# A change to a kernel

A Trainium2 kernel in Tile. Each change is traced through the code before it is run; then its result is given, and at the end why.

## The inputs

From the reference program:

~~~python
D_MODEL = 1024
BATCH = 1
SEQ = 512
DEPTH = 2
DEC_BATCH = 8
DEC_SEQ = 4
PAST_LEN = 4096
PAGE_SIZE = 128
N_MEM = 256
EPS = 1e-6
N_BRANCH = 3
BRANCH_W = D_MODEL // 2
POOL_WINDOWS = (2, 4, 8, 16)
POOL_GROUPS = len(POOL_WINDOWS)
POOL_GW = BRANCH_W // POOL_GROUPS
POOL_BUF = max(POOL_WINDOWS) - 1
DN_HEADS = 4
DN_HD = BRANCH_W // DN_HEADS
DN_CONV = 4
DN_CHUNK = 64
XA_HEADS = 4
XA_HD = BRANCH_W // XA_HEADS
PEER_HEADS = 8
PEER_NKEYS = 128
PEER_N = PEER_NKEYS * PEER_NKEYS
PEER_QD = 256
PEER_HALF = PEER_QD // 2
PEER_TOPK = 16
PEER_BLOCK = 128
OFF_POOL = 0
OFF_Q = OFF_POOL + BRANCH_W
OFF_Z = OFF_Q + 3 * BRANCH_W
OFF_BETA = OFF_Z + BRANCH_W
OFF_ALPHA = OFF_BETA + DN_HEADS
OFF_XQ = OFF_ALPHA + DN_HEADS
OFF_GATE = OFF_XQ + BRANCH_W
IN_COLS = OFF_GATE + N_BRANCH * D_MODEL
kernel_name = 'hybrid_pool_delta_peer_step'
~~~

The reference program's inputs, by name, type and shape:

~~~text
x_prompt: float32 [1, 512, 1024]
x_sample: float32 [8, 4, 1024]
state_pool: float32 [2, 8, 15, 512]
state_conv: float32 [2, 8, 3, 1536]
state_delta: float32 [2, 8, 4, 128, 128]
cache_mem_k: float32 [2, 8, 256, 4, 128]
cache_mem_v: float32 [2, 8, 256, 4, 128]
mem_prompt: float32 [1, 256, 1024]
g_mix: float32 [2, 1024]
w_in: float32 [2, 1024, 6152]
w_conv: float32 [2, 4, 1536]
a_log: float32 [2, 4]
dt_bias: float32 [2, 4]
g_dn_out: float32 [2, 128]
w_pool_grp: float32 [2, 4, 128, 128]
pool_scale: float32 [2, 512]
g_mem: float32 [2, 1024]
w_mem_kv: float32 [2, 1024, 1024]
w_branch: float32 [2, 3, 512, 1024]
w_o: float32 [2, 1024, 1024]
g_ffn: float32 [2, 1024]
w_peer_q: float32 [2, 1024, 2048]
peer_subkeys: float32 [2, 8, 2, 128, 128]
peer_u: float32 [2, 16384, 1024]
peer_v: float32 [2, 16384, 1024]
g_final: float32 [1024]
~~~

## The kernel

This version passes the check below. Parts that the changes do not touch are left out, as marked.

~~~python
import math
from contextlib import ExitStack
import numpy as np
import concourse.bass as bass
import concourse.tile as tile
from concourse import mybir
F32 = mybir.dt.float32
F32R = mybir.dt.float32r
F16 = mybir.dt.float16
U32 = mybir.dt.uint32
AF = mybir.ActivationFunctionType
OP = mybir.AluOpType
AX = mybir.AxisListType
P = 128
L = 2
D = 1024
NK = D // P
TP = 512
TS = 32
N = TP + TS
HN = N // 2
NB = 8
DT_ = 4
BW = 512
H = 4
HD = 128
NMEM = 256
EPS = 1e-6
WINS = (2, 4, 8, 16)
CHUNK = 64
PH = 8
NKEY = 128
TOPK = 16
LEVELS = (1, 2, 4, 8, 16, 32)
# ... lines 35 to 37 left out
NEG = -1e30
# ... lines 39 to 43 left out
OHT = 8
# ... lines 45 to 48 left out
KJ = KEEP * GA
GR = 4
APRE = 96
ROWPRE = 120
ROWSTEP = 2.5
RDONE = 6
PRE = 8
XAT = 20
LASTRUNS = ((2, 0), (1, 0), (2, 1), (0, 0), (1, 1), (0, 1))
LASTORDER = (2, 1, 0)
HERE0 = 2
HEREN = 2
# ... lines 61 to 67 stand in the diff
        self.tc, self.nc, self.a, self.es = tc, tc.nc, a, es
        self.dbg = dbg
        self.build()
    def show(self, name, ap):
        if self.dbg is not None and name in self.dbg:
            self.nc.sync.dma_start(self.a["dbg_" + name], ap)
    def pool(self, name, es=None, **kw):
        kw.setdefault("bufs", 1)
        if kw.get("space") is None:
            kw["reuse_waits"] = "tile"
        return (es or self.es).enter_context(self.tc.tile_pool(name=name, **kw))
    def split(self, hi, lo, src):
        self.nc.scalar.copy(hi, src)
        self.nc.vector.tensor_sub(lo, src, hi.bitcast(F32))
    def weights(self, src, n=1024, wr=None):
        nc = self.nc
        if wr is None:
# ... lines 85 to 90 left out
    def mm3(self, outs, wh, wl, xs, nk):
        nc = self.nc
        q = 0
        for k in range(nk):
            for w, part in ((wh, 0), (wh, 1), (wl, 0)):
                for o, x in zip(outs, xs):
                    nc.tensor.matmul(o, w[:, k * P:(k + 1) * P], x[part][:, k], start=(q == 0), stop=(q == 3 * nk - 1))
                q += 1
    @staticmethod
# ... lines 100 to 105 left out
    def rsqrt(self, pool, v, shape, np_=P):
# ... lines 107 to 110 left out
        if shape[1] == 1:
            nc.vector.scalar_tensor_tensor(t, v, y, y, op0=OP.mult, op1=OP.mult)
# ... lines 113 to 115 left out
        nc.vector.tensor_scalar(t, t, -0.5, 1.5, op0=OP.mult, op1=OP.add)
        nc.vector.tensor_mul(y, y, t)
        return y
    def rms(self, pool, xs, np_, junk):
# ... lines 120 to 123 left out
        for q, x in enumerate(xs):
# ... lines 125 to 128 left out
        nc.vector.tensor_scalar(v, ss[:, 0:1], 1.0 / D, EPS, op0=OP.mult, op1=OP.add)
        if n == 2:
            nc.vector.scalar_tensor_tensor(v, ss[:, 1:2], 1.0 / D, v, op0=OP.mult, op1=OP.add)
        return self.rsqrt(pool, v, [P, 1], np_)
    def rownorm(self, pool, xs, np_, g, h=None):
        if h is None:
# ... lines 135 to 143 left out
    def to_feat(self, h, np_, which, put):
        for s in range(2):
            pt = self.bank(which).rearrange("p (k t) -> p k t", k=4)[:, :, :np_]
# ... lines 147 to 157 left out
        ps = self.mm.tile([P, 2, 512], F32, name="mm")
# ... lines 159 to 161 left out
    def two(ap):
        return ap.rearrange("p (s t) -> p s t", s=2)
    def bank(self, which=0):
        if which == 2:
            self.turn ^= 1
            which = self.turn
        return self.banks[which].tile([P, 512], F32, name="sm")
    def build(self):
# ... lines 170 to 178 left out
        self.ident = kc[:, 0:P]
        self.sel = kc[:, P:]
        self.ones = cp.tile([P, 1], F32, name="ones")
        nc.vector.memset(self.ones, 1.0)
        self.vec = cp.tile([P, L, C_ALL], F32, name="vec")
        self.io = cp.tile([P, P, 2], F16, name="io")
        self.io16 = cp.tile([P, TOPK], F16, name="io16")
        self.rows = cp.tile([P, 2, 8], F16, name="rows")
# ... lines 187 to 189 left out
        self.kd = [self.dp.tile([P, H, NMEM], F32, name=f"kd{l}") for l in range(L)]
# ... lines 191 to 228 left out
    def mixer(self, l):
        nc, a = self.nc, self.a
        with ExitStack() as es:
            mx = self.pool("mx", es)
            self.cm = mx.tile([P, M_ALL, P], F32, name="cm")
            nc.sync.dma_start(self.cm, a["cmat"])
            new_br = lambda: (mx.tile([P, 4, N], F32R, name="brh"), mx.tile([P, 4, N], F32R, name="brl"))
            self.cols = mx.tile([P, 10, 17], F32, name="cols")
            self.rs = mx.tile([P, 34], F32, name="rs")
            self.qkv = mx.tile([P, 12, N], F32, name="qkv")
# ... lines 239 to 241 left out
            with ExitStack() as es2:
                at, cv, pp = (self.pool(n, es2) for n in ("at", "cv", "pp"))
# ... lines 244 to 246 left out
            with ExitStack() as es2:
                self.sgp = self.pool("sgp", es2, side="right")
                es3 = ExitStack()
                dl = self.pool("dl", es3)
# ... lines 251 to 277 left out
    def out_proj(self, l, pool, sink):
        nc = self.nc
        for grp in ((2, 3, 4), (0, 1)):
            ps = {}
            for i in grp:
                if i == 2:
                    ps[i] = [self.bank(1) for _ in range(2)]
# ... lines 285 to 287 left out
            for k in range(NK):
                wh, wl = self.weights(self.a["w_o"][l, k])
                for i in grp:
                    np_ = TILE[i]
                    c = slice(i * P, i * P + np_)
                    for q, (m, w) in enumerate(((self.mh, wh), (self.mh, wl), (self.ml, wh))):
# ... lines 294 to 304 left out
    def gate(self, l, n, dt):
        pg = self.inproj(l, CT_GATE + n * 8 + dt)
        sg = self.sgp.tile([P, N], F32, name="sg", bufs=2)
        self.nc.scalar.activation(self.two(sg), pg[:, :, :HN], AF.Sigmoid)
        return sg
    def branch(self, l, n, br, first, gates=None, done=None):
        nc = self.nc
        for dt in range(NK):
            if gates is None:
# ... lines 314 to 318 left out
            pb = self.mm.tile([P, 2, 512], F32, name="mm")
            self.mmh(pb, wh, wl, *br, 4)
            if first:
                nc.vector.tensor_mul(self.two(self.merged[:, dt]), pb[:, :, :HN], self.two(sg))
            else:
                nc.vector.tensor_mul(self.two(sg), pb[:, :, :HN], self.two(sg))
                nc.vector.tensor_add(self.merged[:, dt], self.merged[:, dt], sg)
            if done is not None:
                done(dt)
    def conv_part(self, l, cv):
        nc, a = self.nc, self.a
        vec = self.vec[:, l]
# ... lines 331 to 337 left out
        nc.sync.dma_start(wb, a["w_ba"][l])
        self.split(wbh, wbl, wb)
        ba = cv.tile([P, 2, 17], F32, name="ba")
        pw = self.mm.tile([P, 2, 512], F32, name="mm")[0:8]
        q = 0
        for k in range(NK):
            for x, w in ((self.hh, wbh), (self.hh, wbl), (self.hl, wbh)):
                for s in range(2):
                    nc.tensor.matmul(pw[:, s, :HN], w[:, k], x[:, k, s * HN:(s + 1) * HN],
                                     start=(q == 0), stop=(q == 3 * NK - 1))
                q += 1
# ... lines 349 to 360 stand in the diff
        for ct in list(range(CT_K, CT_V)) + list(range(0, CT_K)) + list(range(CT_V, CT_POOL)):
            ps = self.inproj(l, ct)
            cx = cv.tile([P, 3 + N], F32, name="cx", bufs=2)
            nc.gpsimd.memset(cx[:, 0:3], 0.0)
            nc.scalar.copy(self.two(cx[:, 3:3 + N]), ps[:, :, :HN])
            cs = cv.tile([P, NB, 7], F32, name="cs", bufs=2)
            nc.gpsimd.tensor_copy(cs[:, :, 0:3], st[:, ct])
            nc.gpsimd.tensor_copy(cs[:, :, 3:7], cx[:, 3 + TP:3 + N].rearrange("p (b t) -> p b t", b=NB))
            nc.gpsimd.tensor_copy(np_[:, ct], cx[:, TP:TP + 3])
            nc.gpsimd.tensor_copy(ns[:, ct], cs[:, :, 4:7])
            y = cv.tile([P, N], F32, name="cy", bufs=2)
            for dst, src in ((y[:, :TP], lambda j: cx[:, j:j + TP]),
                             (y[:, TP:].rearrange("p (b t) -> p b t", b=NB), lambda j: cs[:, :, j:j + DT_])):
                for j in range(4):
                    w = vec[:, C_CONV + ct * 4 + j:C_CONV + ct * 4 + j + 1]
                    if j == 0:
                        nc.vector.tensor_scalar(dst, src(0), w, None, op0=OP.mult)
                    else:
                        nc.vector.scalar_tensor_tensor(dst, src(j), w, dst, op0=OP.mult, op1=OP.add)
            nc.scalar.activation(self.qkv[:, ct], y, AF.Silu)
# ... lines 381 to 390 stand in the diff
        nc.vector.tensor_scalar(v, psq[:, :34], EPS, None, op0=OP.add)
        y = self.rsqrt(cv, v, [P, 34])
        nc.vector.tensor_copy(self.rs, y)
        nc.vector.tensor_scalar(self.rs[:, 0:16], y[:, 0:16], HD ** -0.5, None, op0=OP.mult)
        nc.vector.tensor_scalar(self.rs[:, 32:33], y[:, 32:33], HD ** -0.5, None, op0=OP.mult)
        nc.sync.dma_start(a["nconv_p"][l], np_)
        nc.sync.dma_start(a["nconv_s"][l], ns)
    def gates_small(self, l, cv, ba, vec):
        nc = self.nc
        c = self.cols
        t = [cv.tile([P, 17], F32, name=f"gs{i}") for i in range(5)]
        x, e, s, s2, p = t
        nc.scalar.activation(c[:, 0], ba[:, 0], AF.Sigmoid)
        nc.vector.tensor_add(x, ba[:, 1], vec[:, C_DTB:C_DTB + 17])
        nc.vector.scalar_tensor_tensor(e, x, -1.0, x, op0=OP.mult, op1=OP.max)
        nc.scalar.activation(e, e, AF.Exp, scale=-1.0)
        nc.vector.tensor_scalar(s, e, 2.0, None, op0=OP.add)
# ... lines 408 to 410 left out
        nc.vector.tensor_scalar(p, s2, 1.0 / 15, None, op0=OP.mult)
        for d in (13, 11, 9, 7, 5, 3):
            nc.vector.scalar_tensor_tensor(p, p, 1.0 / d, s2, op0=OP.add, op1=OP.mult)
        nc.vector.scalar_tensor_tensor(p, p, 1.0, s, op0=OP.add, op1=OP.mult)
        nc.vector.tensor_scalar(x, x, 0.0, None, op0=OP.max)
        nc.vector.scalar_tensor_tensor(x, p, 2.0, x, op0=OP.mult, op1=OP.add)
        nc.scalar.activation(e, vec[:, C_ALOG:C_ALOG + 17], AF.Exp)
        nc.vector.scalar_tensor_tensor(c[:, 1], x, -1.0, e, op0=OP.mult, op1=OP.mult)
        pc = self.bank()
        cm = self.cm
        for o, (m64, m4) in ((0, (M_T64, M_T4)), (17, (M_B64, M_B4))):
            nc.tensor.matmul(pc[:, o:o + 16], cm[:, m64], c[:, 1, 0:16], start=True, stop=True)
            nc.tensor.matmul(pc[:, o + 16:o + 17], cm[:, m4], c[:, 1, 16:17], start=True, stop=True)
        nc.vector.tensor_copy(c[:, 2:4].rearrange("p a b -> p (a b)"), pc[:, :34])
        nc.scalar.activation(c[:, 4], c[:, 2], AF.Exp)
        nc.vector.tensor_sub(c[:, 5], c[:, 3], c[:, 2])
        nc.scalar.activation(c[:, 5], c[:, 5], AF.Exp)
        nc.vector.tensor_mul(c[:, 6], c[:, 0], c[:, 4])
    def mem_feats(self, mp, l, mem):
# ... lines 430 to 434 left out
        for i in range(2):
            h = mp.tile([P, D], F32, name="m_h", bufs=2)
            if l == 0:
                r = mp.tile([P, 1], F32, name=f"m_r{i}")
                self.nc.vector.tensor_copy(r, self.rms(mp, [mem[i]], P, h))
                self.mem_r.append(r)
            self.scaled(h, [mem[i]], self.mem_r[i], g, P)
            c = slice(i * P, (i + 1) * P)
            self.to_feat(h, P, 0, lambda k, pt: self.split(mh[:, k:k + 4, c], ml[:, k:k + 4, c], pt))
        return mh, ml
    def mem_kv(self, mp, l, feats):
# ... lines 446 to 448 left out
        for ct in range(4):
            wh, wl = self.weights(a["w_mk"][l, ct])
            ps = self.bank()
            self.mm3([ps[:, :NMEM]], wh, wl, [(mh, ml)], NK)
            nc.scalar.copy(kT[:, ct], ps[:, :NMEM])
        nc.sync.dma_start(a["memk"][l], kT)
        nc.sync.dma_start(self.kd[l], kT)
        vm = mp.tile([P, 2, BW], F32, name="vm_", bufs=2)
        ps = [self.bank() for _ in range(2)]
        for k2 in range(NK // 2):
            wh, wl = self.weights(a["w_mv"][l, k2])
            for kk in range(2):
                k = k2 * 2 + kk
                for q, (x, w) in enumerate(((mh, wh), (mh, wl), (ml, wh))):
                    for i in range(2):
                        nc.tensor.matmul(ps[i], x[:, k, i * P:(i + 1) * P], w[:, kk * BW:(kk + 1) * BW],
                                         start=(k == 0 and q == 0), stop=(k == NK - 1 and q == 2))
        for i in range(2):
# ... lines 467 to 581 stand in the diff
        ss = dl.tile([P, 4], F32, name="f_ss", bufs=2)[:, :nh]
        sq = dl.tile([P, P], F32, name="f_sq", bufs=2)
        for h in range(nh):
            nc.scalar.activation(sq, po[:, h], AF.Square, accum_out=ss[:, h:h + 1])
        v = dl.tile([P, 4], F32, name="f_v", bufs=2)[:, :nh]
        nc.vector.tensor_scalar(v, ss, 1.0 / HD, EPS, op0=OP.mult, op1=OP.add)
        r = self.rsqrt(dl, v, [P, nh])
        on = po
        for h in range(nh):
            nc.vector.tensor_scalar(on[:, h], po[:, h], r[:, h:h + 1], None, op0=OP.mult)
        pt = self.bank(1)
# ... lines 593 to 646 stand in the diff
        def state(h):
            S0 = dl.tile([P, NB, P], F32, name="S0", bufs=2)
            nc.sync.dma_start(S0, a["state_delta"][l, :, h * NB:(h + 1) * NB])
            return S0
# ... lines 651 to 660 stand in the diff
                S0 = state(g // NB)
            nc.tensor.matmul(ps[:, g], S0[:, g % NB], wq[:, g], start=True, stop=True)
# ... lines 663 to 669 stand in the diff
        vn = dl.tile([P, P], F32, name="s_vn")
# ... lines 671 to 682 stand in the diff
            if c % 2 == 0:
                S0 = state(h)
            p = self.bank(1).rearrange("p (b e) -> p b e", b=4)
            for j in range(4):
                b = (c % 2) * 4 + j
                nc.tensor.matmul(p[:, j], kdm[h * 32:(h + 1) * 32, b], vn[h * 32:(h + 1) * 32], start=True, stop=True)
# ... lines 689 to 695 stand in the diff
    def pool_part(self, l, pp, ypool):
        nc, a = self.nc, self.a
        vec = self.vec[:, l]
        st = pp.tile([P, 4, NB, 15], F32, name="p_st")
        nc.sync.dma_start(st, a["state_pool"][l])
        wg = pp.tile([P, 4, P], F32, name="p_wg")
        nc.sync.dma_start(wg, a["w_pool"][l])
        np_ = pp.tile([P, 4, 15], F32, name="p_np")
        ns = pp.tile([P, 4, NB, 15], F32, name="p_ns")
        ramp = pp.tile([P, 16], F32, name="p_ramp")
        nc.vector.tensor_scalar(ramp, self.io[:, 0:16, 0], 1.0, None, op0=OP.add)
        nc.vector.reciprocal(ramp, ramp)
        E = 15
        for ct in range(4):
            win = WINS[ct]
            ps = self.inproj(l, CT_POOL + ct)
            ex = pp.tile([P, E + N], F32, name="p_ex", bufs=2)
            nc.gpsimd.memset(ex[:, 0:E], 0.0)
            nc.scalar.copy(self.two(ex[:, E:E + N]), ps[:, :, :HN])
            es_ = pp.tile([P, NB, E + DT_], F32, name="p_es", bufs=2)
            nc.gpsimd.tensor_copy(es_[:, :, 0:E], st[:, ct])
            nc.gpsimd.tensor_copy(es_[:, :, E:], ex[:, E + TP:].rearrange("p (b t) -> p b t", b=NB))
            nc.gpsimd.tensor_copy(np_[:, ct], ex[:, TP:TP + E])
            nc.gpsimd.tensor_copy(ns[:, ct], es_[:, :, DT_:])
            cur, cur_s, step, lo = ex, es_, 1, 0
            while step < win:
                nx = pp.tile([P, E + TP], F32, name="p_sum", bufs=2)
                nxs = pp.tile([P, NB, E + DT_], F32, name="p_sums", bufs=2)
                lo += step
                nc.vector.tensor_add(nx[:, lo:E + TP], cur[:, lo:E + TP], cur[:, lo - step:E + TP - step])
                nc.vector.tensor_add(nxs[:, :, lo:], cur_s[:, :, lo:], cur_s[:, :, lo - step:E + DT_ - step])
# ... lines 727 to 729 left out
            nc.vector.scalar_tensor_tensor(d[:, r:TP], cur[:, E + r:E + TP], 1.0 / win, ex[:, E + r:E + TP],
                                           op0=OP.mult, op1=OP.subtract)
            nc.vector.tensor_mul(d[:, :r], cur[:, E:E + r], ramp[:, :r])
            nc.vector.tensor_sub(d[:, :r], d[:, :r], ex[:, E:E + r])
            nc.vector.scalar_tensor_tensor(d[:, TP:].rearrange("p (b t) -> p b t", b=NB), cur_s[:, :, E:],
                                           1.0 / win, es_[:, :, E:], op0=OP.mult, op1=OP.subtract)
            yp = pp.tile([P, N], F32, name="p_y")
            for s in range(2):
                pm = self.bank()[:, :HN]
                c = slice(s * HN, (s + 1) * HN)
                nc.tensor.matmul(pm, wg[:, ct], d[:, c], start=True, stop=True)
                nc.scalar.activation(yp[:, c], pm, AF.Copy, scale=vec[:, C_PSC + ct:C_PSC + ct + 1])
            nc.sync.dma_start(ypool[:, ct], yp)
        nc.sync.dma_start(a["npool_p"][l], np_)
        nc.sync.dma_start(a["npool_s"][l], ns)
    def softmax_rows(self, at, ps, nh):
        nc = self.nc
        sc = HD ** -0.5
        mx = at.tile([P, 2], F32, name="a_mx", bufs=2)[:, :nh]
        nc.vector.tensor_reduce(mx, ps, axis=AX.X, op=OP.max)
        nc.vector.tensor_scalar(mx, mx, -sc, None, op0=OP.mult)
        p = at.tile([P, 2, NMEM], F32, name="a_p", bufs=2)[:, :nh]
        sums = at.tile([P, 2], F32, name="a_sum", bufs=2)[:, :nh]
        for j in range(nh):
            nc.scalar.activation(p[:, j], ps[:, j], AF.Exp, bias=mx[:, j:j + 1], scale=sc,
                                 accum_out=sums[:, j:j + 1])
        nc.vector.reciprocal(sums, sums)
        for j in range(nh):
            nc.vector.tensor_scalar(p[:, j], p[:, j], sums[:, j:j + 1], None, op0=OP.mult)
        return p
    def attention(self, l, at, br):
        nc, a = self.nc, self.a
        brh, brl = br
        self.kT = at.tile([P, H, NMEM], F32, name="kT")
        self.vm = at.tile([P, 2, BW], F32, name="vm")
        nc.sync.dma_start(self.kT, self.kd[l])
# ... lines 766 to 770 left out
        for i in range(4):
            pts = []
            for hp in range(2):
# ... lines 774 to 778 left out
                pt = self.bank(1).rearrange("p (h m) -> p h m", h=4)
# ... lines 780 to 785 left out
            po = self.bank(1).rearrange("p (h t) -> p h t", h=4)
# ... lines 787 to 792 left out
        ps = self.bank(1)
# ... lines 794 to 803 left out
        pt = self.bank(1)
# ... lines 805 to 808 left out
        po = self.bank(1)
        pm = at.tile([P, H, 2, NB, TS], F32, name="a_pm")
# ... lines 811 to 823 left out
        pt = self.bank(1)
# ... lines 825 to 866 left out
    def peer(self, l):
# ... lines 868 to 874 left out
        with ExitStack() as es:
# ... lines 876 to 931 left out
            fn = self.pool("fn", es)
# ... lines 933 to 936 left out
            with ExitStack() as es2:
                dv, dn = self.pool("dv", es2), self.pool("dn", es2)
                po = [self.mm.tile([P, 2, 512], F32, name="mm") for _ in range(2)]
                po = [[p[:, 0], p[:, 1]] for p in po] + [[self.bank(1) for _ in range(2)]]
# ... lines 941 to 943 left out
                at = {-(-(o + 1) * (ng - 1) // len(rest)): q for o, q in enumerate(rest)}
# ... lines 945 to 1045 left out
    def gather(self, l, gp, acc, last):
        nc, a = self.nc, self.a
        h2t = []
        for t in range(2):
            h2t.append(gp.tile([P, D], F32, name=f"h2t{t}"))
# ... lines 1051 to 1064 left out
        rows = []
# ... lines 1066 to 1148 left out
    def second_stage(self, sp, val, idx, out):
# ... lines 1150 to 1152 left out
        def tl(name, shape, dt, bufs=1):
            return sp.tile([P, NX] + shape, dt, name=name, bufs=bufs)[:, :nb]
# ... lines 1155 to 1187 left out
        both = tl("oh", [TOPK, TOPK], F16)
# ... lines 1189 to 1200 left out
        sh = [P, nb, TOPK, TOPK]
# ... lines 1202 to 1214 left out
    def make_g(self, l, sp, gd, i, F):
# ... lines 1216 to 1219 left out
        gl = sp.tile([P, P], F16, name="glT")
# ... lines 1221 to 1227 left out
        for c in range(0, P, OHT):
            if c % ST == 0:
                stage = sp.tile([P, P, ST], F32, name="stage", bufs=2)
            sh = [P, OHT // 2, P, 2]
            def row(t):
                return t[:, c:c + OHT].rearrange("p (b t) -> p b t", t=2)[:, :, None, :].to_broadcast(sh)
            keys = self.io[:, None, :, :].to_broadcast(sh)
            p_, q_, qh, ql = (sp.tile(sh, F16, name=n, bufs=2) for n in ("ohp", "ohq", "ohh", "ohl"))
            nc.vector.tensor_tensor(p_, keys, row(i1), op=OP.is_equal)
            nc.vector.tensor_tensor(q_, keys, row(i2), op=OP.is_equal)
            nc.vector.tensor_tensor(qh, q_, row(gh), op=OP.mult)
            nc.vector.tensor_tensor(ql, q_, row(gl), op=OP.mult)
            self.spend(dve=2.9)
            for b in range(0, OHT, 4):
                ps = self.bank(2).rearrange("p (t j) -> p t j", t=4)
                for t in range(4):
                    w, half = (b + t) // 2, t % 2
                    nc.tensor.matmul(ps[:, t], p_[:, w, :, half], qh[:, w, :, half], start=True, stop=False)
                    nc.tensor.matmul(ps[:, t], p_[:, w, :, half], ql[:, w, :, half], start=False, stop=True)
# ... lines 1247 to 1255 left out
def _layout(inp):
    f = {k: np.asarray(v) for k, v in inp.items()}
    o = {}
    def cols(w):
        w = np.asarray(w)
        lead = w.shape[:-2]
        r, c = w.shape[-2:]
        w = w.reshape(*lead, r // P, P, c // P, P)
        n = len(lead)
        w = w.transpose(*range(n), n + 2, n + 1, n, n + 3)
        return np.ascontiguousarray(w).reshape(*lead, c // P, P, (r // P) * P)
    x = np.concatenate([f["x_prompt"].reshape(TP, D), f["x_sample"].reshape(TS, D)], 0)
    o["x"] = np.zeros((5, P, D), np.float32)
    o["x"].reshape(5 * P, D)[:N] = x
# ... lines 1270 to 1274 left out
    for off, n in ((512, 1536), (0, 512), (2048, 512), (2568, 512), (3080, 3072)):
        order.append(w[:, :, off:off + n])
    o["w_in"] = cols(np.concatenate(order, -1))
    o["w_ba"] = np.ascontiguousarray(w[:, :, 2560:2568].reshape(L, NK, P, 8).transpose(0, 2, 1, 3))
    o["w_mk"] = cols(f["w_mem_kv"][:, :, :BW])
    o["w_mv"] = np.ascontiguousarray(
        f["w_mem_kv"][:, :, BW:].reshape(L, NK // 2, 2, P, BW).transpose(0, 1, 3, 2, 4)).reshape(L, NK // 2, P, 2 * BW)
    o["w_branch"] = cols(f["w_branch"])
    o["w_o"] = np.ascontiguousarray(f["w_o"].reshape(L, NK, P, D))
    o["w_pq"] = cols(f["w_peer_q"])
    o["w_pool"] = np.ascontiguousarray(f["w_pool_grp"].transpose(0, 2, 1, 3))
    o["subk"] = np.ascontiguousarray(f["peer_subkeys"].transpose(0, 4, 1, 2, 3).reshape(L, P, 16, NKEY))
    u = f["peer_u"].reshape(L, P, P, NK, P)
    o["u"] = np.ascontiguousarray(u.transpose(0, 2, 4, 3, 1)).reshape(L, P, P, NK * P)
    o["v"] = f["peer_v"]
    o["u_rows"] = f["peer_u"]
    o["state_pool"] = np.ascontiguousarray(f["state_pool"].reshape(L, NB, 15, 4, P).transpose(0, 4, 3, 1, 2))
    o["state_conv"] = np.ascontiguousarray(f["state_conv"].reshape(L, NB, 3, 12, P).transpose(0, 4, 3, 1, 2))
    o["state_delta"] = np.ascontiguousarray(f["state_delta"].transpose(0, 3, 2, 1, 4)).reshape(L, P, 32, P)
    o["cache_k"] = np.ascontiguousarray(f["cache_mem_k"].transpose(0, 4, 3, 1, 2))
    cv = f["cache_mem_v"].reshape(L, NB, 2, P, H, HD)
    o["cache_v"] = np.ascontiguousarray(cv.transpose(0, 3, 4, 1, 2, 5)).reshape(L, P, H, NB, NMEM)
    o["mem"] = f["mem_prompt"].reshape(2, P, D)
    def feat(v):
        return v.reshape(-1, P).T
    vec = []
    for l in range(L):
        parts = [feat(f["pool_scale"][l]), feat(f["g_dn_out"][l]),
# ... lines 1303 to 1321 stand in the diff
    own = (np.arange(2 * P)[None, :] // TS == np.arange(2 * P)[None, :] % TS // DT_) & (i[:, None] >= 0)
    m[M_OWN], m[M_OWN + 1] = own[:, :P], own[:, P:]
    o["cmat"] = np.ascontiguousarray(m.transpose(1, 0, 2))
    o["iota_t"] = np.ascontiguousarray(np.broadcast_to(i[None, :, None], (P, P, 2)).astype(np.float16))
    o["iota16"] = np.ascontiguousarray(np.broadcast_to(np.arange(TOPK)[None, :], (P, TOPK)).astype(np.float16))
    n = np.array([TOPK // (r + 1) for r in range(8)])
    o["rows"] = np.ascontiguousarray(np.broadcast_to(np.stack([np.cumsum(n), n])[None], (P, 2, 8)).astype(np.float16))
    return o
_OUTS = {
    "y": (5, P, D), "npool_p": (L, P, 4, 15), "nconv_p": (L, P, 12, 3), "ndelta_p": (L, P, H, P),
    "memk": (L, P, H, NMEM), "memv": (L, P, 2, BW), "npool_s": (L, P, 4, NB, 15),
    "nconv_s": (L, P, 12, NB, 3), "ndelta_s": (L, P, 32, P),
}
def _unlayout(r):
    y = np.asarray(r["y"]).reshape(5 * P, D)[:N]
    c = np.ascontiguousarray
    return (
        c(y[:TP].reshape(1, TP, D)), c(y[TP:].reshape(NB, DT_, D)),
        c(r["npool_p"].transpose(0, 3, 2, 1).reshape(L, 1, 15, BW)),
        c(r["nconv_p"].transpose(0, 3, 2, 1).reshape(L, 1, 3, 3 * BW)),
        c(r["ndelta_p"].transpose(0, 2, 1, 3).reshape(L, 1, H, HD, HD)),
        c(r["memk"].transpose(0, 3, 2, 1).reshape(L, 1, NMEM, H, HD)),
        c(r["memv"].transpose(0, 2, 1, 3).reshape(L, 1, NMEM, H, HD)),
        c(r["npool_s"].transpose(0, 3, 4, 2, 1).reshape(L, NB, 15, BW)),
        c(r["nconv_s"].transpose(0, 3, 4, 2, 1).reshape(L, NB, 3, 3 * BW)),
        c(r["ndelta_s"].reshape(L, P, H, NB, P).transpose(0, 3, 2, 1, 4)),
    )
def kernel(**inputs):
# ... lines 1350 to 1359 left out
    return _unlayout({k: np.asarray(r.results[0][k]) for k in _OUTS})
~~~

## The check

Each version is built for the chip and then run in the instruction-level simulator with its race detector on. The run must end, and the outputs must be finite and agree with the reference within bounds. A version can fail by a data race, a semaphore race, a deadlock, NaN or inf, wrong values, a read of memory that it has not written, or a refusal by the build. The simulator fills memory that was never written with NaN and refuses most reads of bytes that still belong to an earlier tile. Tile gives a tile its slot at its first write; tiles of one tag take their slots in the order in which the code first writes them, while other ready work may be reordered; a deadlock over slots is found when the kernel is built.

## Change 1, to the kernel above

~~~diff
--- before.py
+++ after.py
@@ -61,7 +61,9 @@
 CT_Q, CT_K, CT_V, CT_POOL, CT_Z, CT_XQ, CT_GATE = 0, 4, 8, 12, 16, 20, 24
 C_PSC, C_GDN, C_CONV, C_ALOG, C_DTB = 0, 4, 5, 53, 70
 C_ALL = 87
-M_T64, M_B64, M_N64, M_T4, M_B4, M_N4, M_LV, M_BM, M_OWN, M_ALL = 0, 1, 2, 3, 4, 5, 6, 12, 13, 15
+M_T64, M_B64, M_T4, M_B4, M_N4, M_LV, M_BM, M_OWN, M_PAIR, M_ALL = 0, 1, 2, 3, 4, 5, 7, 8, 10, 14
+Q_N, Q_I, Q_LV = 0, 1, 2
+HALVES = ((0, CHUNK), (CHUNK, P))
 K_ALL = P + TS
 class Body:
     def __init__(self, tc, a, es, dbg=None):
@@ -349,12 +351,14 @@
         bt = cv.tile([P, N], F32, name="bt")[0:8]
         nc.scalar.copy(self.two(bt), pw[:, :, :HN])
         pb = self.bank()
-        for i in range(4):
-            nc.tensor.transpose(pb[:, i * 8:(i + 1) * 8], bt[:, i * P:(i + 1) * P], self.ident[0:8, 0:8])
+        for i in range(TP // CHUNK):
+            for r, (lo, hi) in enumerate(HALVES):
+                nc.tensor.matmul(pb[lo:hi, i * 4:(i + 1) * 4], bt[:, i * CHUNK:(i + 1) * CHUNK], self.ident[0:8, r:8:2],
+                                 start=True, stop=True)
         for h in range(H):
             nc.tensor.matmul(pb[h * 32:(h + 1) * 32, 32:34], bt[:, TP:N], self.ident[0:8, h:8:4], start=True, stop=True)
-        nc.vector.tensor_copy(ba[:, :, 0:16].rearrange("p s (i h) -> p i s h", h=H),
-                              pb[:, 0:32].rearrange("p (i s h) -> p i s h", s=2, h=H))
+        nc.vector.tensor_copy(ba[:, :, 0:16].rearrange("p s (i h) -> p i s h", h=2),
+                              pb[:, 0:32].rearrange("p (i s h) -> p i s h", s=2, h=2))
         nc.vector.tensor_copy(ba[:, :, 16], pb[:, 32:34])
         self.gates_small(l, cv, ba, vec)
         psq = self.bank()
@@ -381,10 +385,12 @@
             if ct < CT_V:
                 sq = cv.tile([P, N], F32, name="csq", bufs=2)
                 nc.scalar.activation(sq, self.qkv[:, ct], AF.Square)
-                for i in range(4):
-                    nc.tensor.matmul(psq[:, ct * 4 + i:ct * 4 + i + 1], sq[:, i * P:(i + 1) * P], self.ones,
+                h, s = ct % 4, ct // 4
+                lo, hi = HALVES[h % 2]
+                for i in range(TP // CHUNK):
+                    o = s * 16 + i * 2 + h // 2
+                    nc.tensor.matmul(psq[lo:hi, o:o + 1], sq[:, i * CHUNK:(i + 1) * CHUNK], self.ones,
                                      start=True, stop=True)
-                h, s = ct % 4, ct // 4
                 nc.tensor.matmul(psq[h * 32:(h + 1) * 32, 32 + s:33 + s], sq[:, TP:N], self.ones,
                                  start=True, stop=True)
         v = cv.tile([P, 34], F32, name="c_v")
@@ -467,115 +473,167 @@
             nc.scalar.copy(vm[:, i], ps[i])
         nc.sync.dma_start(a["memv"][l], vm)
         nc.sync.dma_start(self.vd[l], vm)
-    def delta_prep(self, g, dl, kraw, qraw, vraw, nh):
+    @staticmethod
+    def by_head(t):
+        return t.rearrange("p (c q) (r t) -> p c (q r) t", c=2, r=2)
+    @staticmethod
+    def by_chunk(x):
+        return x.rearrange("p h (c t) -> p c h t", c=2)
+    def pairs_of(self, fn):
+        for b in range(4):
+            for lo, hi in HALVES:
+                fn(b, lo, hi)
+    def delta_prep(self, g, dl, kraw, qraw, vraw):
         nc, cm = self.nc, self.cm
         c0 = g * 4
-        w = nh * P
-        sh = [P, nh, P]
-        smp = nh == 1
-        lev = LEVELS[:2] if smp else LEVELS
+        pm = cm[:, M_PAIR:].rearrange("p a b -> p (a b)").rearrange("p (a b) -> p a b", b=CHUNK)
+        def full():
+            return self.bank().rearrange("p (b t) -> p b t", b=4)
+        def half():
+            return self.bank()[:, :4 * CHUNK].rearrange("p (b t) -> p b t", b=4)
+        def col(j):
+            return self.cols[:, j, c0:c0 + 4, None].to_broadcast([P, 4, P])
+        def tl(name, bufs=1):
+            return dl.tile([P, 4, P], F32, name=name, bufs=bufs)
+        def th(name, bufs=1):
+            return dl.tile([P, 4, CHUNK], F32, name=name, bufs=bufs)
+        def mask(i):
+            return pm[:, i:i + 1].to_broadcast([P, 4, CHUNK])
+        def rows(x):
+            p = full()
+            for b in range(4):
+                nc.tensor.transpose(p[:, b], x[:, b:b + 1].to_broadcast([P, P]), self.ident)
+            return p
+        def product(w, x):
+            p = half()
+            self.pairs_of(lambda b, lo, hi: nc.tensor.matmul(p[lo:hi, b], w[lo:hi, b], x(b, lo, hi),
+                                                             start=True, stop=True))
+            return p
+        k, q, kb, qg = tl("d_k"), tl("d_q"), tl("d_x"), tl("d_qg", 2)
+        nc.vector.tensor_mul(self.by_head(k), self.by_chunk(kraw), self.by_head(rows(self.rs[:, 16 + c0:20 + c0])))
+        nc.vector.tensor_mul(kb, k, rows(self.cols[:, 0, c0:c0 + 4]))
+        nc.vector.tensor_mul(self.by_head(q), self.by_chunk(qraw), self.by_head(rows(self.rs[:, c0:c0 + 4])))
+        pg = full()
+        for b in range(4):
+            nc.tensor.matmul(pg[:, b], self.cols[:, 1, c0 + b:c0 + b + 1].to_broadcast([P, P]), cm[:, M_T64],
+                             start=True, stop=True)
+        egr = tl("d_egr")
+        nc.scalar.activation(egr, pg, AF.Exp)
+        gl = dl.tile([P, 2, H], F32, name="d_gl", bufs=2)
+        nc.gpsimd.tensor_copy(gl, self.by_head(egr)[:, :, :, CHUNK - 1])
+        nc.vector.tensor_mul(qg, q, egr)
+        ph = half()
+        self.pairs_of(lambda b, lo, hi: nc.tensor.matmul(
+            ph[lo:hi, b], self.cols[lo:hi, 1, c0 + b:c0 + b + 1].to_broadcast([CHUNK, CHUNK]), cm[lo:hi, M_T64, lo:hi],
+            start=True, stop=True))
+        et = th("d_et")
+        for b in range(4):
+            nc.vector.scalar_tensor_tensor(et[:, b], ph[:, b], self.cols[:, 2, c0 + b:c0 + b + 1], pm[:, Q_N],
+                                           op0=OP.subtract, op1=OP.add)
+        nc.scalar.activation(et, et, AF.Exp)
+        at, attn = th("d_at"), th("d_attn", 2)
+        for dst, x in ((at, kb), (attn, q)):
+            pa = half()
+            self.pairs_of(lambda b, lo, hi: nc.tensor.matmul(pa[lo:hi, b], k[:, b, lo:hi], x[:, b, lo:hi],
+                                                             start=True, stop=True))
+            nc.vector.tensor_mul(dst, pa, et)
+        pk = full()
+        for b in range(4):
+            nc.tensor.transpose(pk[:, b], k[:, b], self.ident)
+        kbg, kd, vb = tl("d_kbg"), tl("d_kd", 2), tl("d_egr")
+        nc.vector.tensor_mul(kbg, pk, col(6))
+        nc.vector.tensor_mul(kd, pk, col(5))
+        vo = tl("d_vo")
+        nc.gpsimd.tensor_copy(self.by_head(vo), self.by_chunk(vraw))
+        pk = full()
+        for b in range(4):
+            nc.tensor.transpose(pk[:, b], vo[:, b], self.ident)
+        nc.vector.tensor_mul(vb, pk, col(0))
+        dtm = th("d_dt", 2)
+        for i in range(len(LEVELS)):
+            ats = th("d_ats")
+            nc.gpsimd.tensor_tensor(ats, at, mask(Q_LV + i), op=OP.mult)
+            if i == 0:
+                nc.vector.tensor_tensor(dtm, mask(Q_I), ats, op=OP.subtract)
+                p = product(dtm, lambda b, lo, hi: self.ident[lo:hi, lo:hi])
+                dm = th("d_d", 2)
+                nc.scalar.copy(dm, p)
+                continue
+            p = product(ats, lambda b, lo, hi: dm[lo:hi, b])
+            xm = th("d_xm")
+            nc.scalar.copy(xm, p)
+            p2 = product(dtm, lambda b, lo, hi: xm[lo:hi, b]) if i + 1 < len(LEVELS) else None
+            p = product(xm, lambda b, lo, hi: dtm[lo:hi, b])
+            if p2 is not None:
+                dn = th("d_d", 2)
+                nc.vector.tensor_sub(dn, dm, p2)
+                dm = dn
+            dn = th("d_dt", 2)
+            nc.vector.tensor_sub(dn, dtm, p)
+            dtm = dn
+        pu = full()
+        self.pairs_of(lambda b, lo, hi: nc.tensor.matmul(pu[lo:hi, b], dtm[lo:hi, b], vb[lo:hi, b], start=True, stop=True))
+        u = tl("d_u", 2)
+        nc.scalar.copy(u, pu)
+        pw = (half(), half())
+        self.pairs_of(lambda b, lo, hi: nc.tensor.matmul(pw[lo // CHUNK][:, b], kbg[lo:hi, b], dtm[lo:hi, b],
+                                                         start=True, stop=True))
+        wt = tl("d_wt", 2)
+        for p, (lo, hi) in zip(pw, HALVES):
+            nc.scalar.copy(wt[:, :, lo:hi], p)
+        return dict(u=u, wt=wt, attn=attn, qg=qg, kd=kd, gl=gl)
+    def sample_prep(self, dl, kraw, qraw, vraw):
+        nc, cm = self.nc, self.cm
+        sh = [P, P]
         def psum():
-            return self.bank()[:, :w].rearrange("p (h t) -> p h t", h=nh)
+            return self.bank()[:, :P]
         def col(j):
-            return self.cols[:, j, c0:c0 + nh, None].to_broadcast(sh)
+            return self.cols[:, j, 16:17].to_broadcast(sh)
         def tl(name, bufs=1):
-            return dl.tile([P, nh, P], F32, name=name, bufs=bufs)
-        two = 1 if smp else 2
-        def rows(cs):
+            return dl.tile(sh, F32, name=name, bufs=bufs)
+        def rows(c):
             p = psum()
-            for h in range(nh):
-                nc.tensor.transpose(p[:, h], cs[h].to_broadcast([P, P]), self.ident)
+            nc.tensor.transpose(p, c.to_broadcast(sh), self.ident)
             return p
-        if smp:
-            rk = [self.rs[:, 33:34]]
-            rq = [self.rs[:, 32:33]]
-        else:
-            rk = [self.rs[:, 16 + h * 4 + g:17 + h * 4 + g] for h in range(H)]
-            rq = [self.rs[:, h * 4 + g:1 + h * 4 + g] for h in range(H)]
-        k, q, kb, qg = tl("d_k"), tl("d_q"), tl("d_x"), tl("d_qg", two)
-        nc.vector.tensor_mul(k, kraw, rows(rk))
-        nc.vector.tensor_mul(kb, k, rows([self.cols[:, 0, c0 + h:c0 + h + 1] for h in range(nh)]))
-        nc.vector.tensor_mul(q, qraw, rows(rq))
-        pg = psum()
-        for h in range(nh):
-            nc.tensor.matmul(pg[:, h], self.cols[:, 1, c0 + h:c0 + h + 1].to_broadcast([P, P]),
-                             cm[:, M_T4 if smp else M_T64], start=True, stop=True)
+        def product(w, x):
+            p = psum()
+            nc.tensor.matmul(p, w, x, start=True, stop=True)
+            return p
+        def flip(x):
+            p = psum()
+            nc.tensor.transpose(p, x, self.ident)
+            return p
+        k, q, kb, qg = tl("d_k"), tl("d_q"), tl("d_x"), tl("d_qg")
+        nc.vector.tensor_mul(k, kraw, rows(self.rs[:, 33:34]))
+        nc.vector.tensor_mul(kb, k, rows(self.cols[:, 0, 16:17]))
+        nc.vector.tensor_mul(q, qraw, rows(self.rs[:, 32:33]))
+        pg = product(self.cols[:, 1, 16:17].to_broadcast(sh), cm[:, M_T4])
         egr, et = tl("d_egr"), tl("d_et")
         nc.scalar.activation(egr, pg, AF.Exp)
-        gl = None
-        if not smp:
-            gl = dl.tile([P, 2, nh], F32, name="d_gl", bufs=2)
-            for hf in range(2):
-                nc.gpsimd.tensor_copy(gl[:, hf], egr[:, :, (hf + 1) * CHUNK - 1])
-        for h in range(nh):
-            nc.vector.scalar_tensor_tensor(et[:, h], pg[:, h], self.cols[:, 2, c0 + h:c0 + h + 1],
-                                           cm[:, M_N4 if smp else M_N64], op0=OP.subtract, op1=OP.add)
+        nc.vector.scalar_tensor_tensor(et, pg, self.cols[:, 2, 16:17], cm[:, M_N4], op0=OP.subtract, op1=OP.add)
         nc.scalar.activation(et, et, AF.Exp)
         nc.vector.tensor_mul(qg, q, egr)
-        pa = psum()
-        for h in range(nh):
-            nc.tensor.matmul(pa[:, h], k[:, h], kb[:, h], start=True, stop=True)
-        at = tl("d_at")
-        nc.vector.tensor_mul(at, pa, et)
-        pa = psum()
-        for h in range(nh):
-            nc.tensor.matmul(pa[:, h], k[:, h], q[:, h], start=True, stop=True)
-        attn = tl("d_attn", two)
-        nc.vector.tensor_mul(attn, pa, et)
-        pk = psum()
-        for h in range(nh):
-            nc.tensor.transpose(pk[:, h], k[:, h], self.ident)
-        kbg, kd, vb = tl("d_et"), tl("d_kd", two), tl("d_vb" if smp else "d_egr")
+        at, attn = tl("d_at"), tl("d_attn")
+        nc.vector.tensor_mul(at, product(k, kb), et)
+        nc.vector.tensor_mul(attn, product(k, q), et)
+        pk = flip(k)
+        kbg, kd, vb = tl("d_et"), tl("d_kd"), tl("d_vb")
         nc.vector.tensor_mul(kbg, pk, col(6))
         nc.vector.tensor_mul(kd, pk, col(5))
-        pk = psum()
-        for h in range(nh):
-            nc.tensor.transpose(pk[:, h], vraw[:, h], self.ident)
-        nc.vector.tensor_mul(vb, pk, col(0))
-        dtm = tl("d_dt", 2)
-        for i, s in enumerate(lev):
-            ats = tl("d_ats")
-            nc.gpsimd.tensor_tensor(ats, at, cm[:, M_LV + i][:, None, :].to_broadcast(sh), op=OP.mult)
-            if i == 0:
-                nc.vector.tensor_tensor(dtm, self.ident[:, None, :].to_broadcast(sh), ats, op=OP.subtract)
-                p = psum()
-                for h in range(nh):
-                    nc.tensor.transpose(p[:, h], dtm[:, h], self.ident)
-                dm = tl("d_d", 2)
-                nc.scalar.copy(dm, p)
-                continue
-            p = psum()
-            for h in range(nh):
-                nc.tensor.matmul(p[:, h], ats[:, h], dm[:, h], start=True, stop=True)
-            xm = tl("d_x")
-            nc.scalar.copy(xm, p)
-            if i + 1 < len(lev):
-                p = psum()
-                for h in range(nh):
-                    nc.tensor.matmul(p[:, h], dtm[:, h], xm[:, h], start=True, stop=True)
-                dn = tl("d_d", 2)
-                nc.vector.tensor_sub(dn, dm, p)
-                dm = dn
-            p = psum()
-            for h in range(nh):
-                nc.tensor.matmul(p[:, h], xm[:, h], dtm[:, h], start=True, stop=True)
-            dn = tl("d_dt", 2)
-            nc.vector.tensor_sub(dn, dtm, p)
-            dtm = dn
-        pu = psum()
-        for h in range(nh):
-            if smp:
-                nc.tensor.matmul(pu[:, h], vb[:, h], dtm[:, h], start=True, stop=True)
-            else:
-                nc.tensor.matmul(pu[:, h], dtm[:, h], vb[:, h], start=True, stop=True)
-        u = tl("d_u", two)
-        nc.scalar.copy(u, pu)
-        pw = psum()
-        for h in range(nh):
-            nc.tensor.matmul(pw[:, h], kbg[:, h], dtm[:, h], start=True, stop=True)
-        wt = tl("d_wt", two)
-        nc.scalar.copy(wt, pw)
-        return dict(u=u, wt=wt, attn=attn, qg=qg, kd=kd, egr=egr, gl=gl)
+        nc.vector.tensor_mul(vb, flip(vraw), col(0))
+        dtm, ats, dm, xm = tl("d_dt", 2), tl("d_ats", 2), tl("d_d"), tl("d_x")
+        nc.gpsimd.tensor_tensor(ats, at, cm[:, M_LV], op=OP.mult)
+        nc.vector.tensor_sub(dtm, self.ident, ats)
+        nc.scalar.copy(dm, flip(dtm))
+        ats = tl("d_ats", 2)
+        nc.gpsimd.tensor_tensor(ats, at, cm[:, M_LV + 1], op=OP.mult)
+        nc.scalar.copy(xm, product(ats, dm))
+        dn = tl("d_dt", 2)
+        nc.vector.tensor_sub(dn, dtm, product(xm, dtm))
+        u, wt = tl("d_u"), tl("d_wt")
+        nc.scalar.copy(u, product(vb, dn))
+        nc.scalar.copy(wt, product(kbg, dn))
+        return dict(u=u, wt=wt, attn=attn, qg=qg, kd=kd, egr=egr)
     def delta_finish(self, l, dl, po, t0, nh):
         nc = self.nc
         w = nh * P
@@ -593,54 +651,59 @@
         for h in range(nh):
             nc.tensor.transpose(pt[:, h * P:(h + 1) * P], on[:, h], self.ident)
         n = w // 4
-        nc.vector.scalar_tensor_tensor(self.qkv[:, 0:H, t0:t0 + n], pt[:, :w].rearrange("p (h t) -> p h t", h=4),
-                                       self.vec[:, l, C_GDN:C_GDN + 1], self.z[:, :, t0:t0 + n],
-                                       op0=OP.mult, op1=OP.mult)
+        dst, z = self.qkv[:, 0:H, t0:t0 + n], self.z[:, :, t0:t0 + n]
+        if nh == 1:
+            parts = [(dst, pt[:, :w].rearrange("p (h t) -> p h t", h=4), z)]
+        else:
+            x = self.by_head(pt.rearrange("p (b t) -> p b t", b=4))
+            dst, z = self.by_chunk(dst), self.by_chunk(z)
+            parts = [(dst[:, c], x[:, c], z[:, c]) for c in range(2)]
+        for d, x, y in parts:
+            nc.vector.scalar_tensor_tensor(d, x, self.vec[:, l, C_GDN:C_GDN + 1], y, op0=OP.mult, op1=OP.mult)
     def delta(self, l, dl):
         nc, a = self.nc, self.a
         S = None
-        def psum():
-            return self.bank(1).rearrange("p (h e) -> p h e", h=H)
         def prep(g):
             t0 = g * P
             return self.delta_prep(g, dl, self.qkv[:, CT_K:CT_V, t0:t0 + P], self.qkv[:, 0:CT_K, t0:t0 + P],
-                                   self.qkv[:, CT_V:CT_POOL, t0:t0 + P], H)
+                                   self.qkv[:, CT_V:CT_POOL, t0:t0 + P])
+        heads = [(h // 2, h, *HALVES[h % 2]) for h in range(H)]
         todo = [prep(0)]
         for g in range(4):
-            t0 = g * P
             if g < 3:
                 todo.append(prep(g + 1))
             r = todo.pop(0)
-            vn = dl.tile([P, H, P], F32, name="d_vn")
-            on = dl.tile([P, H, P], F32, name="f_o")
-            for hf in range(2):
-                lo, hi = hf * CHUNK, (hf + 1) * CHUNK
-                if S is None:
-                    nc.vector.tensor_copy(vn[lo:hi], r["u"][lo:hi])
-                else:
-                    p = psum()
-                    for h in range(H):
-                        nc.tensor.matmul(p[lo:hi, h], r["wt"][:, h, lo:hi], S[:, h], start=True, stop=True)
-                    nc.vector.tensor_sub(vn[lo:hi], r["u"][lo:hi], p[lo:hi])
-                p = psum()
-                for h in range(H):
-                    nc.tensor.matmul(p[:, h], r["kd"][lo:hi, h], vn[lo:hi, h], start=True, stop=True)
+            on = dl.tile([P, 4, P], F32, name="f_o")
+            for c in range(2):
+                blk = slice(c * 2, c * 2 + 2)
+                u, wt, kd, qg, attn = (r[n][:, blk] for n in ("u", "wt", "kd", "qg", "attn"))
+                vn = u
+                if S is not None:
+                    p = self.bank(1)[:, :2 * P].rearrange("p (b e) -> p b e", b=2)
+                    for b, h, lo, hi in heads:
+                        nc.tensor.matmul(p[lo:hi, b], wt[:, b, lo:hi], S[:, h], start=True, stop=True)
+                    vn = dl.tile([P, 2, P], F32, name="d_vn", bufs=2)
+                    nc.vector.tensor_sub(vn, u, p)
+                ps = [self.bank(1)[:, :2 * P].rearrange("p (b e) -> p b e", b=2) for _ in range(2)]
+                for b, h, lo, hi in heads:
+                    nc.tensor.matmul(ps[h % 2][:, b], kd[lo:hi, b], vn[lo:hi, b], start=True, stop=True)
                 S2 = dl.tile([P, H, P], F32, name="d_S", bufs=2)
-                if S is None:
-                    nc.vector.tensor_copy(S2, p)
-                else:
-                    for h in range(H):
-                        nc.vector.scalar_tensor_tensor(S2[:, h], S[:, h], r["gl"][:, hf, h:h + 1], p[:, h],
+                for h in (0, 2, 1, 3):
+                    if S is None:
+                        nc.vector.tensor_copy(S2[:, h], ps[h % 2][:, h // 2])
+                    else:
+                        nc.vector.scalar_tensor_tensor(S2[:, h], S[:, h], r["gl"][:, c, h:h + 1], ps[h % 2][:, h // 2],
                                                        op0=OP.mult, op1=OP.add)
-                p = psum()
-                for h in range(H):
+                p = self.bank(1)[:, :2 * P].rearrange("p (b e) -> p b e", b=2)
+                for pair in (heads[:2], heads[2:]):
                     if S is not None:
-                        nc.tensor.matmul(p[lo:hi, h], r["qg"][:, h, lo:hi], S[:, h], start=True, stop=False)
-                    nc.tensor.matmul(p[lo:hi, h], r["attn"][lo:hi, h, lo:hi], vn[lo:hi, h],
-                                     start=S is None, stop=True)
-                nc.scalar.copy(on[lo:hi], p[lo:hi])
+                        for b, h, lo, hi in pair:
+                            nc.tensor.matmul(p[lo:hi, b], qg[:, b, lo:hi], S[:, h], start=True, stop=False)
+                    for b, h, lo, hi in pair:
+                        nc.tensor.matmul(p[lo:hi, b], attn[lo:hi, b], vn[lo:hi, b], start=S is None, stop=True)
+                nc.scalar.copy(on[:, blk], p)
                 S = S2
-            self.delta_finish(l, dl, on, t0, H)
+            self.delta_finish(l, dl, on, g * P, 4)
         nc.sync.dma_start(a["ndelta_p"][l], S)
     def delta_sample(self, l, dl):
         nc, a = self.nc, self.a
@@ -651,10 +714,10 @@
         raw = dl.tile([P, 3, P], F32, name="s_raw")
         for s in range(3):
             nc.gpsimd.tensor_copy(raw[:, s].rearrange("p (h t) -> p h t", h=4), self.qkv[:, s * 4:s * 4 + 4, TP:N])
-        r = self.delta_prep(4, dl, raw[:, 1:2], raw[:, 0:1], raw[:, 2:3], 1)
+        r = self.sample_prep(dl, raw[:, 1], raw[:, 0], raw[:, 2])
         wq = dl.tile([P, 32, 8], F32, name="s_wq")
-        nc.vector.tensor_copy(wq[:, :, 0:4], r["wt"][:, 0].rearrange("p (g t) -> p g t", t=4))
-        nc.vector.tensor_copy(wq[:, :, 4:8], r["qg"][:, 0].rearrange("p (g t) -> p g t", t=4))
+        nc.vector.tensor_copy(wq[:, :, 0:4], r["wt"].rearrange("p (g t) -> p g t", t=4))
+        nc.vector.tensor_copy(wq[:, :, 4:8], r["qg"].rearrange("p (g t) -> p g t", t=4))
         ps = self.bank(1)[:, :256].rearrange("p (g t) -> p g t", t=8)
         for g in range(32):
             if g % NB == 0:
@@ -663,7 +726,7 @@
         vnT = dl.tile([P, P], F32, name="s_vnT")
         o1 = dl.tile([P, P], F32, name="s_o1")
         nc.vector.tensor_sub(vnT.rearrange("p (g t) -> p g t", t=4),
-                             r["u"][:, 0].rearrange("p (g t) -> p g t", t=4), ps[:, :, 0:4])
+                             r["u"].rearrange("p (g t) -> p g t", t=4), ps[:, :, 0:4])
         nc.vector.tensor_copy(o1.rearrange("p (g t) -> p g t", t=4), ps[:, :, 4:8])
         pt = self.bank(1)
         nc.tensor.transpose(pt[:, :P], vnT, self.ident)
@@ -671,12 +734,12 @@
         nc.vector.tensor_copy(vn, pt[:, :P])
         po = self.bank(1)
         nc.tensor.matmul(po[:, :P], o1, self.ident, start=True, stop=False)
-        nc.tensor.matmul(po[:, :P], r["attn"][:, 0], vn, start=False, stop=True)
+        nc.tensor.matmul(po[:, :P], r["attn"], vn, start=False, stop=True)
         on = dl.tile([P, 1, P], F32, name="f_o")
         nc.scalar.copy(on[:, 0], po[:, :P])
         self.delta_finish(l, dl, on, TP, 1)
         kdm = dl.tile([P, NB, P], F32, name="s_kdm")
-        nc.vector.tensor_tensor(kdm, r["kd"].to_broadcast([P, NB, P]),
+        nc.vector.tensor_tensor(kdm, r["kd"][:, None].to_broadcast([P, NB, P]),
                                 self.cm[:, M_BM, 0:NB][:, :, None].to_broadcast([P, NB, P]), op=OP.mult)
         for c in range(8):
             h = c // 2
@@ -689,7 +752,7 @@
             for j in range(4):
                 b = (c % 2) * 4 + j
                 g = c * 4 + j
-                nc.vector.scalar_tensor_tensor(S0[:, b], S0[:, b], r["egr"][:, 0, g * 4 + 3:g * 4 + 4], p[:, j],
+                nc.vector.scalar_tensor_tensor(S0[:, b], S0[:, b], r["egr"][:, g * 4 + 3:g * 4 + 4], p[:, j],
                                                op0=OP.mult, op1=OP.add)
             if c % 2 == 1:
                 nc.sync.dma_start(a["ndelta_s"][l, :, h * NB:(h + 1) * NB], S0)
@@ -1303,19 +1366,24 @@
                  f["w_conv"][l].reshape(4, 12, P).transpose(2, 1, 0).reshape(P, 48)]
         for name in ("a_log", "dt_bias"):
             v = f[name][l]
-            parts += [np.broadcast_to(np.tile(v, 4), (P, 16)), np.repeat(v, 32)[:, None]]
+            parts += [np.repeat(np.tile(v.reshape(1, 2, 2), (8, 1, 1)).reshape(16, 2).T, CHUNK, 0), np.repeat(v, 32)[:, None]]
         vec.append(np.concatenate(parts, 1))
     o["vec"] = np.ascontiguousarray(np.stack(vec, 1))
     i = np.arange(P)
     m = np.zeros((M_ALL, P, P), np.float32)
-    for c, (mt, mb, mn) in ((CHUNK, (M_T64, M_B64, M_N64)), (DT_, (M_T4, M_B4, M_N4))):
+    for c, (mt, mb) in ((CHUNK, (M_T64, M_B64)), (DT_, (M_T4, M_B4))):
         same = i[:, None] // c == i[None, :] // c
         m[mt] = same & (i[:, None] <= i[None, :])
         m[mb] = same
-        m[mn] = np.where(m[mt] > 0, 0.0, NEG)
-    for q, s in enumerate(LEVELS):
+    m[M_N4] = np.where(m[M_T4] > 0, 0.0, NEG)
+    levels = []
+    for s in LEVELS:
         blk = i[:, None] // (2 * s) == i[None, :] // (2 * s)
-        m[M_LV + q] = blk & ((i[:, None] // s) % 2 == 0) & ((i[None, :] // s) % 2 == 1)
+        levels.append(blk & ((i[:, None] // s) % 2 == 0) & ((i[None, :] // s) % 2 == 1))
+    m[M_LV], m[M_LV + 1] = levels[:2]
+    pair = [np.where(m[M_T64] > 0, 0.0, NEG), np.eye(P)] + levels
+    pair = np.stack([np.concatenate([x[:CHUNK, :CHUNK], x[CHUNK:, CHUNK:]]) for x in pair], 1)
+    m[M_PAIR:] = pair.reshape(P, 4, P).transpose(1, 0, 2)
     sel = i[:, None] % TS == np.arange(TS)[None, :]
     o["cid"] = np.ascontiguousarray(np.concatenate([np.eye(P), sel], 1).astype(np.float32))
     m[M_BM, :, :NB] = (i[:, None] // DT_) % NB == np.arange(NB)[None, :]
~~~

### Trace

1. The diff, hunk by hunk.
- Constants: `M_N64` is dropped, `M_PAIR` = 10, `M_ALL` goes 15 to 14, `HALVES` is new.
- `conv_part`, `pb`: 16 matmuls into partition halves replace 4 transposes; `ba` columns are reordered.
- `conv_part`, `psq`: single-column matmuls into halves, column `o`.
- `delta_prep`: rewritten on head pairs; `bank()` tiles through `full`/`half`; tags `d_*`, new `d_vo`, `d_kbg`, `d_xm`.
- `sample_prep`: the old `nh == 1` path, split off.
- `delta_finish`: two writes of `qkv` by chunk.
- `delta`: new recurrence on `bank(1)`, `d_vn` bufs=2.
- `delta_sample`: `[:, 0]` indices removed.
- `_layout`: `a_log`/`dt_bias` columns and pair masks.

2. Layout of `ba`. In `bt`, rows 0–3 are beta and rows 4–7 alpha. `ident[0:8, r:8:2]` picks rows r, r+2, r+4, r+6. Column i*4 + s*2 + hp of `pb`, half r, holds chunk i, head 2hp+r. The copy puts it at `ba[:, s, i*2+hp]`. Trips i=0..7 and r=0,1 fill `pb[0:128, 0:32]`. `psq` uses `o = s*16 + i*2 + h//2` with half `h % 2`, the same order. For ct=0, i=0, o=0; for ct=7, i=7, o=31 on partitions 64–127. All 32 columns are written on both halves. On the host, `reshape(16, 2).T` gives [r, i*2+hp] = v[2hp+r], repeated over 64 partitions, which matches. In `gates_small`, `M_T64` and `M_B64` are block-diagonal in 64, so each half sums one head within one chunk.

3. Views in `delta_prep`. With c0 = 4g, block b = 2c+q is column 4g+2c+q = (2g+c)*2+q: chunk 2g+c, pair q. `by_head` merges `(q r)` with steps 128 and 64, so head 2q+r sits at step 64, a regular pattern. `by_chunk` gives [p, c, h, t]. `rows` spreads the per-partition value (r t) along the free axis, as `k[:, b]` needs. `gl[:, c, h]` takes element 63 of each head's run of `egr`, the chunk's full decay.

4. Masks. `pair` is [128, 8, 64], reshaped to [128, 4, 128] and stored in `m[10:14]`. `pm` undoes this, so index 0 is the NEG mask, 1 the identity and 2..7 the levels; `Q_LV + 5` = 7 is in range. `M_LV` holds 5 and 6, `M_BM` 7, `M_OWN` 8 and 9, with no overlap. `et[j, i]` = exp(G[i] − G[j]) for j ≤ i, as before.

5. Do row tiles share a PSUM bank? `product` issues `matmul(p[lo:hi, b], w[lo:hi, b], x(b, lo, hi))` for lo=0 and then lo=64 into one tile `p`. Operands starting at partition 0 and at 64 are different row tiles. The Trainium skill, "PSUM — Partial Sum Buffer", quotes the vendor that different row tiles must not access one bank at once. Its measurement of the error concerns one bank and one quadrant. Here tile (0,0) writes partitions 0–63 and tile (64,64) writes 64–127, so quadrants 0–1 and 2–3 are disjoint. The same holds for `ph`, `pu` and the `attn` matmuls. By the measured rule this closes; by the coarser per-bank wording it stays possible.

6. Where both row tiles write all 128 partitions, the banks are separate. `pw = (half(), half())` is indexed `pw[lo // CHUNK]`, and `ps[h % 2]` comes from two `bank(1)` tiles. Both need two live slots of tag `sm`. The creation of `self.banks` is left out. The printed `mem_kv` accumulates into two `bank()` tiles interleaved and `out_proj` takes two `bank(1)` tiles, so each pool holds at least two slots.

7. Consecutive tiles with two slots in `bank(1)`. In `delta`, `p` takes slot A, `ps[0]` slot B, `ps[1]` slot A after `tensor_sub(vn, u, p)` has read `p`. That read depends on the `wt` matmuls, on `u` and on a slot of `d_vn`, all from earlier code. The output `p` takes a slot after the `S2` updates for h=0,2 free `ps[0]`; those need the `kd` matmuls issued earlier. No cycle forms. A reused slot waits on a VectorE or ScalarE read, which itself follows the earlier matmuls.

8. `bank()` slots in `delta_prep`. `pg` is freed by the `Exp`, `ph` by the four `et` writes, `pk` by `kbg` and `kd`. In the level loop `p2` and `p` are live together, two slots, and the first `p` was freed by `scalar.copy(xm, p)`. The late-bound `dm` and `dtm` in the lambdas are evaluated inside `product`, before reassignment.

9. SBUF tags. `vb` reuses `d_egr` (bufs=1): `egr` is last read by the `gl` copy and `tensor_mul(qg, q, egr)`, both earlier. `kbg` now has its own tag. `d_dt` and `d_d` alternate over two slots, each new tile reading the previous. `u`, `wt`, `kd`, `qg`, `attn`, `gl` have bufs=2: prep(g) and prep(g+1) are live, and prep(g+2) is written after group g's reads. At g=0, c=0, `vn = u` only adds readers. In `sample_prep`, `kbg` on `d_et` follows the last read of `et`; `xm` on `d_x` follows `product(k, kb)`. `d_ats` is bufs=1 in `delta_prep` and bufs=2 in `sample_prep`; whether both share one pool depends on lines left out. The same split between bufs values was made by `two` before, for `d_qg` and others.

10. Accumulation flags of the output. For pair heads 0,1: `qg` matmuls with `start=True` write [0:64, 0] and [64:128, 0], clearing bits on their own quadrants only. The `attn` matmuls then add with `start=False`. Pair 2,3 starts afterwards and clears bits over columns 0–127, whose groups are already closed; the data stays. Matmuls complete in program order, as the Trainium skill, "TensorE: Matmul & The Clock Gate", states.

11. Same bank and quadrant, different tile shape? The `qg` matmul spans rows 0–127; the `attn` matmul for head 1 uses rows 64–127 on partitions 64–127. They share array rows, and it is an ordinary accumulation on one output. After pair one, `qg` for head 2 (full rows, partitions 0–63) follows `attn` head 0 (rows 0–63, same quadrants), again overlapping rows. No two disjoint row tiles meet in one quadrant.

12. Recurrence values. `wt[:, b, lo:hi]` is [d, token] for head 2q+r, `heads` gives b = h//2 within `blk`, and `S[:, h]` matches. `S2[:, h]` reads `ps[h % 2][:, h // 2]`, written by that head. At i=0 `product(dtm, ident)` is a 64×64 transpose per half. `on[:, blk]` fills both halves; `delta_finish` transposes each block and `by_head` maps it back to [c, h, t]. The `qkv` q-columns of group g are overwritten after prep(g) read them.

13. Engines and space. GpSimd touches only SBUF (`gl`, `vo`, `ats`). `gl` reads `egr` from ScalarE, `ats` reads `at` from VectorE. Each VectorE instruction has at most one PSUM tensor input, and all start at partition 0. `d_vo`, `d_kbg` and `d_xm` add 5 KiB, while halved tiles and the smaller `cm` return more.

14. Weighing. Indices, masks and slots close on printed lines. The riskiest new access is the pair of row-tile matmuls into one bank in `product`, closed by `p[lo:hi, b]` keeping them on disjoint quadrants, with `pw` and `ps` split where partitions overlap. A bank conflict counted per whole bank is the remaining possible failure. The forecast is a pass.

Verdict before the run: it passes the check (chance of passing: 66 in 100).

### Result

The version passed the check. It also gave the right result on a Trainium2 chip.

## Why change 1 passed

A near version failed with a data race:

~~~text
PsumBankConflict: PSUM bank conflict (core 0): PE WRITE(sm_3605) and the earlier PE WRITE(sm_3605) both use PSUM bank 1, partitions 0-31, and nothing orders them: the earlier instruction is PE instruction #2214 and engine PE is only synchronized with PE instructions through #2199. PSUM collision: two Tensor Engine matmuls from different row tiles (stationary operands at SBUF partitions 0 and 64, tiling mode 64x128) write the same PSUM bank quadrant (partitions 0-127 and 0-127) without ordering. The PE array runs different row tiles of one tiling mode concurrently; on trn2 this is NRT error 1004 (PSUM_COLLISION) at 4 or more fp32 columns per matmul and silently wrong sums at 1-2 columns.
[cut]
~~~

From that version to this one:

~~~diff
--- before.py
+++ after.py
@@ -576,9 +576,10 @@
         u = tl("d_u", 2)
         nc.scalar.copy(u, pu)
-        pw = full()
-        self.pairs_of(lambda b, lo, hi: nc.tensor.matmul(pw[:, b, lo:hi], kbg[lo:hi, b], dtm[lo:hi, b],
+        pw = (half(), half())
+        self.pairs_of(lambda b, lo, hi: nc.tensor.matmul(pw[lo // CHUNK][:, b], kbg[lo:hi, b], dtm[lo:hi, b],
                                                          start=True, stop=True))
         wt = tl("d_wt", 2)
-        nc.scalar.copy(wt, pw)
+        for p, (lo, hi) in zip(pw, HALVES):
+            nc.scalar.copy(wt[:, :, lo:hi], p)
         return dict(u=u, wt=wt, attn=attn, qg=qg, kd=kd, gl=gl)
     def sample_prep(self, dl, kraw, qraw, vraw):
@@ -684,13 +685,13 @@
                     vn = dl.tile([P, 2, P], F32, name="d_vn", bufs=2)
                     nc.vector.tensor_sub(vn, u, p)
-                p = self.bank(1).rearrange("p (h e) -> p h e", h=H)
+                ps = [self.bank(1)[:, :2 * P].rearrange("p (b e) -> p b e", b=2) for _ in range(2)]
                 for b, h, lo, hi in heads:
-                    nc.tensor.matmul(p[:, h], kd[lo:hi, b], vn[lo:hi, b], start=True, stop=True)
+                    nc.tensor.matmul(ps[h % 2][:, b], kd[lo:hi, b], vn[lo:hi, b], start=True, stop=True)
                 S2 = dl.tile([P, H, P], F32, name="d_S", bufs=2)
-                if S is None:
-                    nc.vector.tensor_copy(S2, p)
-                else:
-                    for h in range(H):
-                        nc.vector.scalar_tensor_tensor(S2[:, h], S[:, h], r["gl"][:, c, h:h + 1], p[:, h],
+                for h in (0, 2, 1, 3):
+                    if S is None:
+                        nc.vector.tensor_copy(S2[:, h], ps[h % 2][:, h // 2])
+                    else:
+                        nc.vector.scalar_tensor_tensor(S2[:, h], S[:, h], r["gl"][:, c, h:h + 1], ps[h % 2][:, h // 2],
                                                        op0=OP.mult, op1=OP.add)
                 p = self.bank(1)[:, :2 * P].rearrange("p (b e) -> p b e", b=2)
~~~

The change packs two heads into partition halves, so `pairs_of` issues matmuls whose operands start at SBUF partitions 0 and 64: two row tiles. The deciding rule is in the message, and the Trainium skill, "PSUM — Partial Sum Buffer", gives the same measurement: two row tiles of one tiling mode run concurrently and collide when they write one bank and one quadrant. That page also quotes the vendor's coarser wording, per whole bank; the message counts per quadrant.

Outputs written as `p[lo:hi, b]`, `ph[lo:hi, b]` and `pu[lo:hi, b]` follow the halves, so the quadrants are disjoint. Two places do not. `kbg[lo:hi, b]` and `kd[lo:hi, b]` are 64×128 stationaries, and each matmul writes all 128 partitions. That fits the message's "tiling mode 64x128" and "partitions 0-127 and 0-127".

The near version put both halves into one tile, at `pw[:, b, lo:hi]` and at `p[:, h]`; disjoint columns do not help. This version separates them with `pw[lo // CHUNK][:, b]` and `ps[h % 2][:, b]`, two live tiles each. The message names only `sm_3605`, not the lines; `pw` is likely the pair, since `prep(0)` is traced before the recurrence. A version with only one of the two splits is not shown. The right result on the chip supports the shared-bank writes on disjoint quadrants for that run.

The trace in hindsight. The forecast was right. Step 6 decided it, finding `pw` and `ps` split into two tiles where both row tiles write all 128 partitions; step 5 closed the half-partition outputs by quadrant.

Step 9 is false in "The same split between bufs values was made by `two` before": the old code gave `d_qg` bufs=2 for the prompt and 1 for the sample, while `d_ats` has 1 for the prompt and 2 for the sample.

The creation of `self.banks` is left out, so step 6 inferred at least two slots from other printed uses and step 7 assumed two; step 9 left open which pool is handed to `sample_prep`. Step 13 formed no space total. The pass settles these and the per-bank doubt of step 14 for the checker.

To carry over. When a change packs heads into partition halves and issues matmuls from operands at partitions 0 and 64, work out each output's partition range from the stationary's column count. Where both row tiles are of one tiling mode and reach the same quadrant without ordering, check that each writes its own PSUM tile; different columns of one bank do not separate them.
